# A change to a kernel

A Trainium2 kernel in raw Bass. Each change is traced through the code before it is run; then its result is given, and at the end why.

## The inputs

From the reference program:

~~~python
D_MODEL = 1024
BATCH = 1
SEQ = 512
DEPTH = 2
GRID_W = 64
CTX_LEN = 256
D_MIX = D_MODEL
GROUP_W = D_MIX // 4
HEAD_DIM = 64
NA_HEADS = GROUP_W // HEAD_DIM
NA_WIN_ROWS = 8
NA_WIN_COLS = 16
CONV_CH = GROUP_W
CONV_K = 31
GQA_Q_HEADS = GROUP_W // HEAD_DIM
GQA_KV_HEADS = GQA_Q_HEADS // 2
DIFF_HEADS = 4
DIFF_QK_DIM = GROUP_W // (2 * DIFF_HEADS)
DIFF_V_DIM = 2 * DIFF_QK_DIM
N_EXPERTS = 16
D_EXPERT = D_MODEL
EC_CAPACITY_FACTOR = 2
Q_BLOCK = 128
ROPE_BASE = 10000.0
EPS = 1e-6
IN_SPLITS = (
    NA_HEADS * HEAD_DIM, NA_HEADS * HEAD_DIM, NA_HEADS * HEAD_DIM,
    2 * CONV_CH,
    GQA_Q_HEADS * HEAD_DIM, GQA_KV_HEADS * HEAD_DIM, GQA_KV_HEADS * HEAD_DIM,
    2 * DIFF_HEADS * DIFF_QK_DIM, 2 * DIFF_HEADS * DIFF_QK_DIM, DIFF_HEADS * DIFF_V_DIM,
)
D_IN = sum(IN_SPLITS)
IN_OFFSETS = tuple(int(v) for v in np.cumsum(IN_SPLITS)[:-1])
kernel_name = "hybrid_parallel_group_diffusion_block"
~~~

The reference program's inputs, by name, type and shape:

~~~text
x: float32 [1, 512, 1024]
c: float32 [1, 1024]
ctx: float32 [1, 256, 1024]
c_ctx: float32 [1024]
norm1_g: float32 [2, 1024]
w_mod: float32 [2, 1024, 6144]
b_mod: float32 [2, 6144]
w_in: float32 [2, 1024, 2560]
na_rpb: float32 [2, 4, 15, 31]
conv_dw_w: float32 [2, 31, 256]
conv_dw_b: float32 [2, 256]
conv_ln_g: float32 [2, 256]
conv_ln_b: float32 [2, 256]
conv_pw_w: float32 [2, 256, 256]
conv_pw_b: float32 [2, 256]
gqa_qn_g: float32 [2, 64]
gqa_kn_g: float32 [2, 64]
diff_lq1: float32 [2, 32]
diff_lk1: float32 [2, 32]
diff_lq2: float32 [2, 32]
diff_lk2: float32 [2, 32]
diff_norm_g: float32 [2, 64]
w_out: float32 [2, 1024, 1024]
norm2_g: float32 [2, 1024]
w_router: float32 [2, 1024, 16]
w_gate: float32 [2, 16, 1024, 1024]
w_up: float32 [2, 16, 1024, 1024]
w_down: float32 [2, 16, 1024, 1024]
final_g: float32 [1024]
~~~

## The kernel

This version passes the check below. Parts that the changes do not touch are left out, as marked.

~~~python
from contextlib import ExitStack
import math
import numpy as np
import concourse.bass as bass
from concourse import mybir
F32 = mybir.dt.float32
ALU = mybir.AluOpType
ACT = mybir.ActivationFunctionType
AX = mybir.AxisListType
P = 128
D = 1024
KD = D // P
LAT, CTX = 512, 256
TOK = LAT + CTX
TL, TC = LAT // P, CTX // P
LAYERS = 2
GRID_W, ROWS = 64, LAT // 64
# ... lines 18 to 22 left out
E = 16
# ... lines 24 to 26 left out
BLK = 512
MOD_BLOCKS = 6 * D // BLK
IN_BLOCKS = 5
OUT_BLOCKS = D // BLK
# ... lines 31 to 33 left out
SMALL = {}
# ... lines 35 to 38 left out
    SMALL[_name] = (_at, _at + _n)
    _at += _n
SMALL_N = _at
# ... lines 42 to 57 left out
TAB_AT = ACC_AT + max(2 * ACCW, TOK + 2 * LAT)
TA_AT = TAB_AT + 4 * LAT
TB_AT = TA_AT + TOK
BIAS_DR = 14
BT_AT = WORK_AT
EX_AT = BT_AT + 4 * BIAS_DR * GRID_W
PT_AT = EX_AT + 3 * TOK
# ... lines 65 to 87 left out
def program(nc, a, out):
    ctx = ExitStack()
    with ctx:
# ... lines 91 to 96 left out
        small = sb("small", [P, LAYERS, SMALL_N])
# ... lines 98 to 100 left out
        cond_w = sb("cond_w", [P, KD, 32])
        mod = sb("mod", [P, LAYERS, 48, 2])
# ... lines 103 to 110 left out
        ps = ctx.enter_context(nc.psum_tensor("ps", [P, 8, 512], F32))
        route = nc.dram_tensor("route", [E, 2, TOK], F32, kind="Internal").ap()
        def view(at, *shape, parts=P):
            n = int(np.prod(shape))
            v = arena[0:parts, at:at + n]
            if len(shape) == 2:
                v = v.rearrange("p (a b) -> p a b", b=shape[1])
            if len(shape) == 3:
                v = v.rearrange("p (a b c) -> p a b c", b=shape[1], c=shape[2])
            return v
        def sm(l, name):
            lo, hi = SMALL[name]
            return small[:, l, lo:hi]
        def cst(name, parts=P):
            lo, hi = CONST[name]
            return const[0:parts, lo:hi]
# ... lines 127 to 137 left out
        rope_tmp = [view(ACC_AT + TOK + i * LAT, LAT) for i in range(2)]
        bt = view(BT_AT, 4, BIAS_DR * GRID_W)
        ex = view(EX_AT, 3, TOK)
        pt = view(PT_AT, TOK)
        qst = view(QST_AT, 16, P)
        pw = view(PW_AT, 2, 256)
        otok = view(OT_AT, TOK)
        utok = view(UTOK_AT, 6, D)
        gl, gc = view(GL_AT, TL, P), view(GC_AT, TC, 64)
        s_lat, s_ctx = view(SL_AT, LAT), view(SC_AT, CTX)
        yl, yc = view(YL_AT, D), view(YC_AT, D)
# ... lines 149 to 155 stand in the diff
        he = [view(HE_AT + i * KD * 64, KD, 64) for i in range(3)]
        h_tok = [view(HTOK_AT + i * 512, 512) for i in range(3)]
        filled = [ctx.enter_context(nc.semaphore(f"filled{s}")) for s in range(RING)]
        used = [ctx.enter_context(nc.semaphore(f"used{s}")) for s in range(RING)]
        names = ("loaded x_loaded stored cond_tanh cond_done mod_mm mod_cp mod_pk mod_ev self0 gain_done lam_dot lam_exp fin_mm fin_sq "
                 "fin_root fin_rinv fin_out").split()
        sig = {n: ctx.enter_context(nc.semaphore(n)) for n in names}
        SINCE = {}
        for names_, n_ in (("n1_sq n1_mm n1_pre n1_u n2_sq n2_mm n2_pre n2_u o_mm o_ev", 8), ("t_mm t_ev", 15),
                           ("v_mm v_ev", 18), ("z_done c_sq c_lin c_tanh c_pw c_out dn_sq dn_mm dn_root dn_done", 2),
# ... lines 166 to 171 left out
        def since(n, l):
            return l * SINCE[n]
# ... lines 174 to 176 left out
        ATTN = {"q_st": (10, 10), "s_mm": (16, 16), "s_max": (16, 16), "s_exp": (16, 16), "p_diff": (4, 4), "t_mm": (24, 12),
                "t_dve": (12, 12), "t_act": (12, 0), "o_mm": (12, 12), "o_ev": (12, 12), "y_mm": (2, 2), "y_ev": (2, 2),
# ... lines 179 to 183 left out
        for l in range(LAYERS):
            for n in per_layer:
                sig[n, l] = ctx.enter_context(nc.semaphore(f"{n}_{l}"))
# ... lines 187 to 216 stand in the diff
            return TOK if (l == 0 or kind == "k") else LAT
        HN = [(4, "q"), (5, "q"), (6, "k")]
# ... lines 219 to 240 left out
        def _(sp):
            sp.dma_start(cond[:], a["cond"]).then_inc(sig["loaded"], 16)
            sp.dma_start(const[:], a["const"]).then_inc(sig["loaded"], 16)
            sp.dma_start(small[:], a["small"]).then_inc(sig["loaded"], 16)
            def fill(n, src):
                s = n % RING
# ... lines 247 to 270 stand in the diff
            for k in range(KD):
                sp.wait_ge(sig["fin_out"], k + 1)
                sp.dma_start(out[:, k, :], u[:, k, 0:LAT]).then_inc(sig["stored"], 16)
            sp.wait_ge(sig["stored"], 16 * KD)
        @block.tensor
        def _(pe):
            def ready(n, p3=None):
                s = n % RING
                v = 16 * (n // RING + 1)
                pe.wait_ge(filled[s], v if p3 is None else p3 * 48 + v)
                return ring[:, s, :, :]
            def release(held, p3=0):
                if held:
# ... lines 284 to 315 stand in the diff
                    for t0, n, c in parts:
                        mm = pe.matmul(ps[:, c, 0:n], cst("ones_d"), ex[:, k % 2, t0:t0 + n],
                                       start=k == 0, stop=k == KD - 1)
                    mm.then_inc(sig[which + "_mm", l], 1)
            pe.wait_ge(sig["loaded"], 48)
            for l in range(LAYERS):
# ... lines 322 to 339 stand in the diff
                        kind, _, ct, _ = T_TILES[step[1]]
                        if nt >= 2:
                            pe.wait_ge(sig["t_ev", l], since("t_ev", l) + nt - 1)
                        b = 2 * (nt % 2)
                        halves = [(0, LAT, b)] + ([(LAT, CTX, b + 1)] if t_width(l, kind) > LAT else [])
                        for k in range(KD):
                            for t0, n, bb in halves:
                                mm = pe.matmul(ps[:, bb, 0:n], w[:, k, P * ct:P * ct + P], u[:, k, t0:t0 + n],
# ... lines 348 to 355 stand in the diff
                        if nv >= 2:
                            pe.wait_ge(sig["v_ev", l], since("v_ev", l) + nv - 1)
                        for k in range(KD):
                            if nv == 0:
                                pe.wait_ge(sig["n1_u", l], since("n1_u", l) + k + 1)
                            mm = pe.matmul(ps[:, 4 + nv % 2, 0:cn], u[:, k, P * t:P * t + P],
# ... lines 362 to 369 stand in the diff
                            for t0, n, c in pc:
                                s0 = t0 + (2 * HALO if c else 0)
                                mm = pe.matmul(ps[:, 6 + c, 0:n], cst("ones_c"), acc[:, j, s0:s0 + n],
                                               start=j == 0, stop=j == 1)
                        mm.then_inc(sig["c_mean", l], 1)
                    elif what == "c_var":
                        pe.wait_ge(sig["c_sq", l], since("c_sq", l) + 2)
                        for j in range(2):
                            for t0, n, c in pc:
                                mm = pe.matmul(ps[:, 6 + c, 0:n], cst("ones_c"), tmp[j][:, t0:t0 + n],
# ... lines 380 to 394 left out
                    elif what == "hn":
                        pe.wait_ge(sig["t_ev", l], since("t_ev", l) + len(T_TILES))
                        pe.wait_ge(sig["c_out", l], since("c_out", l) + 2)
                        for i, (tile, g) in enumerate(HN):
                            pe.wait_ge(sig["hn_sq", l], since("hn_sq", l) + i + 1)
                            wd = t_width(l, g)
                            for t0, n, c in parts_of(0)[:1 if wd == LAT else 2]:
                                mm = pe.matmul(ps[:, (0, 2, 6)[i] + c, 0:n], cst("ones_h"), hn_tmp[i][:, t0:t0 + n],
                                               start=True, stop=True)
                            mm.then_inc(sig["hn_mm", l], 1)
                    elif what == "rope":
                        i = step[1]
# ... lines 407 to 410 left out
                            pe.wait_ge(sig["rp_done", l], since("rp_done", l) + i - 1)
                        if i >= 4:
# ... lines 413 to 423 stand in the diff
                for kind in kinds(l):
                    s, s0 = at_sem, attn_since(l, kind)
# ... lines 426 to 429 left out
                    def outputs_transposed(it):
                        pe.wait_ge(s["o_ev"], s0["o_ev"] + it * 12 + 12)
                        for x in range(6):
                            mm = pe.transpose(ps[:, 6 + x // 4, P * (x % 4):P * (x % 4) + P],
                                              otok[:, P * x:P * x + P], cst("ident"))
                            if x in (3, 5):
                                mm.then_inc(s["y_mm"], 1)
                    def tile(it, first):
# ... lines 438 to 448 left out
                        for i in range(12):
# ... lines 450 to 460 left out
                            for x, kt in enumerate(ktiles):
                                if i and x == 4:
                                    pe.wait_ge(s["o_ev"], it * 12 + (s0["o_ev"] + i))
                                mm = pe.transpose(ps[:, 6 + x // 4, P * (x % 4):P * (x % 4) + P],
                                                  src[:, P * x:P * x + P], cst("ident"))
                                if x in (3, len(ktiles) - 1):
                                    mm.then_inc(s["t_mm"], 1)
# ... lines 468 to 473 left out
                            if i and not lat:
                                pe.wait_ge(s["o_ev"], it * 12 + (s0["o_ev"] + i))
# ... lines 476 to 479 left out
                            mm.then_inc(s["o_mm"], 1)
# ... lines 481 to 487 left out
                wp = parts_of(0)[:2 - l]
                for i in range(2):
                    pe.wait_ge(sig["dn_sq", l], since("dn_sq", l) + i + 1)
                    for t0, n, c in wp:
                        mm = pe.matmul(ps[:, 2 * i + c, 0:n], cst("ones_h"), ex[:, i, t0:t0 + n], start=True, stop=True)
# ... lines 493 to 516 stand in the diff
                for k in range(KD):
                    pe.wait_ge(sig["n2_u", l], since("n2_u", l) + k + 1)
                    for g in range(nt // 2):
                        mm = pe.matmul(ps[32 * g:32 * g + 32, 2, 0:256], wr[:, E * k:E * k + 32],
                                       u[:, k, 256 * g:256 * g + 256], start=k == 0, stop=k == KD - 1,
                                       tile_position=(0, 32 * g))
                mm.then_inc(sig["r_grp", l], 1)
                pe.wait_ge(sig["r_cpy", l], since("r_cpy", l) + 1)
                for x in range(2):
                    mm = pe.transpose(ps[:, 3, P * x:P * x + 16 * nt], rt[0:16 * nt, P * x:P * x + P],
                                      cst("ident", 16 * nt)[:, 0:16 * nt])
                mm.then_inc(sig["r_mm", l], 1)
                pe.wait_ge(sig["o_ev", l], since("o_ev", l) + 8)
                for x in range(2 * nt):
                    if x >= 2:
                        pe.wait_ge(sig["ut_ev", l], since("ut_ev", l) + x - 1)
                    for y in range(4):
                        mm = pe.transpose(ps[:, 4 + x % 2, P * y:P * y + P],
                                          u[:, 4 * (x % 2) + y, P * (x // 2):P * (x // 2) + P], cst("ident"))
                    mm.then_inc(sig["ut_mm", l], 1)
                pe.wait_ge(sig["r_aff", l], since("r_aff", l) + 1)
                for t in range(nt):
# ... lines 539 to 545 stand in the diff
                mm.then_inc(sig["r_ptr", l], 1)
                both = l == 0
                XW = 192 if both else P
                pe.wait_ge(sig["ut_ev", l], since("ut_ev", l) + 2 * nt)
                pe.wait_ge(sig["mod_ev"], 2 * MOD_BLOCKS)
                xe = [view(XE_AT + i * KD * 192, KD, XW) for i in range(2)]
# ... lines 552 to 569 left out
                def block_products(i, bank, cols, stationary, w):
                    for k in range(KD):
                        for c in range(2):
# ... lines 573 to 576 left out
                            for e in range(2):
                                g = 32 * (2 * c + e)
                                mm = pe.matmul(ps[g:g + 32, bank, cols:cols + 256], stationary(k, 2 + e),
                                               w[e][:, k, 256 * c:256 * c + 256], start=k == 0, stop=k == KD - 1,
                                               tile_position=(0, g))
                        if k == 1:
                            while held:
                                release(held.pop(0))
                    return mm
                pe.wait_ge(sig["e_clear", l], 1)
                gather(0, 0)
                with pe.Fori(0, PAIRS // 2) as pp:
# ... lines 589 to 595 stand in the diff
                            x0 = (0, 128, 64, 96)[i] if both else 64 * i
                            return xe[buf][:, k, x0:x0 + (64 if i < 2 else 32)]
                        def hidden(k, i):
                            return he[i][:, k, :] if i < 2 else he[2][:, k, 32 * (i - 2):32 * (i - 2) + 32]
                        def transpose_h(i):
                            pe.wait_ge(sig["e_h", l], pp * (2 * NI) + NI * half_p + i + 1)
                            for q in range(4):
                                mm = pe.transpose(ps[:, 2 * i, P * q:P * q + P], h_tok[i][:, P * q:P * q + P], cst("ident"))
                            mm.then_inc(sig["e_ht"], 1)
                        for x in range(4):
                            half, gu = x // 2, x % 2
                            w = []
                            for e in range(2):
# ... lines 609 to 612 left out
                                if not both:
                                    held = [(n, sig["e_gu", l], pp * 16 + 8 * half_p + 2 * x + e + 1)]
                            if x == 3:
                                transpose_h(0)
                            if both:
# ... lines 618 to 621 left out
                                held = [(n0 + 2 * x + e, sig["e_cgu"], pp * 8 + 4 * half_p + x + 1) for e in range(2)]
                        dn = 0
                        for dh in range(2):
                            w = []
                            for i in range(NI):
# ... lines 627 to 634 left out
                                if i == 2:
                                    held = [(n0 + 8 + 2 * dh + e, sig["e_dn", l], count) for e in range(2)]
                                elif not both:
                                    held = [(n, sig["e_dn", l], count)]
# ... lines 639 to 660 left out
        def _(act):
            act.wait_ge(sig["loaded"], 48)
            act.activation(cond_t[:], cond[:], ACT.Tanh, scale=0.5).then_inc(sig["cond_tanh"], 1)
            def norm(which, l, parts):
                for k in range(KD):
                    if k >= 2:
                        act.wait_ge(sig[which + "_mm", l], since(which + "_mm", l) + k - 1)
                    if which == "n2":
                        act.wait_ge(sig["o_ev", l], since("o_ev", l) + k + 1)
# ... lines 670 to 674 left out
                act.activation(ex[:, 2, 0:t1], bank2(0, t1), ACT.Sqrt, bias=cst("eps")).then_inc(sig[which + "_root", l], 1)
# ... lines 676 to 682 left out
            for l in range(LAYERS):
                if l == 0:
                    act.wait_ge(sig["x_loaded"], 16)
                    act.wait_ge(sig["lam_dot"], 2 * LAYERS)
# ... lines 687 to 689 left out
                nt = nv = 0
                pc = parts_of(0)[:2 - l]
                wc = pc[-1][0] + pc[-1][1]
                for step in P_STEPS:
                    what = step[0]
                    if what == "t":
# ... lines 696 to 698 left out
                        act.wait_ge(sig["t_mm", l], since("t_mm", l) + nt + 1)
# ... lines 700 to 708 left out
                    elif what == "v":
                        _, _, cn, v0 = V_COLS[step[1]]
                        act.wait_ge(sig["v_mm", l], since("v_mm", l) + nv + 1)
# ... lines 712 to 721 left out
                    elif what == "c_var":
                        act.wait_ge(sig["c_var", l], since("c_var", l) + 1)
                        act.activation(tmp[2][:, 0:wc], bank2(6, wc), ACT.Sqrt,
                                       bias=cst("eps")).then_inc(sig["c_root", l], 1)
# ... lines 726 to 732 left out
                    elif what == "c_pw":
                        co = step[1]
                        act.wait_ge(sig["c_pw", l], since("c_pw", l) + co + 1)
                        act.activation(conv_y[:, co, 0:wc], bank2(6, wc), ACT.Identity, scale=0.5,
                                       bias=sm(l, "pw_b")[:, co:co + 1]).then_inc(sig["c_out", l], 1)
# ... lines 738 to 741 left out
                    elif what == "hn":
                        for i, (tile, g) in enumerate(HN):
                            wd = t_width(l, g)
                            act.wait_ge(sig["hn_mm", l], since("hn_mm", l) + i + 1)
                            act.activation(hn_tmp[i][:, 0:wd], bank2((0, 2, 6)[i], wd), ACT.Sqrt,
                                           bias=cst("eps")).then_inc(sig["hn_root", l], 1)
                act.wait_ge(sig["v_mm", l], since("v_mm", l) + nv)
                act.activation(u[:, 2:4, 0:wc], conv_y[:, :, 0:wc], ACT.Copy).then_inc(sig["c_y", l], 1)
                for kind in kinds(l):
# ... lines 751 to 761 left out
                    def tile(it, first):
                        def exp(j):
# ... lines 764 to 772 left out
                        for i in range(12):
                            if lat:
                                act.wait_ge(s["t_mm"], it * 24 + (s0["t_mm"] + 2 * i + 2))
# ... lines 776 to 786 left out
                for i in range(2):
                    act.wait_ge(sig["dn_mm", l], since("dn_mm", l) + i + 1)
                    act.activation(ex[:, i, 0:wc], bank2(2 * i, wc), ACT.Sqrt, bias=cst("eps")).then_inc(sig["dn_root", l], 1)
                act.wait_ge(sig["dn_done", l], since("dn_done", l) + 2)
                norm("n2", l, parts_of(l, True))
                nt = TL + (TC if l == 0 else 0)
                act.wait_ge(sig["r_cp", l], since("r_cp", l) + 1)
                act.activation(lg[:, 0:nt, :], lg[:, 0:nt, :], ACT.Exp).then_inc(sig["r_exp", l], 1)
# ... lines 795 to 799 left out
                act.activation(afft[:, 0:P * nt], psf[0:E, 0:P * nt], ACT.Copy, scale=0.5).then_inc(sig["r_afft", l], 1)
# ... lines 801 to 809 left out
                act.wait_ge(sig["ut_ev", l], since("ut_ev", l) + 2 * nt)
# ... lines 811 to 850 left out
            for k in range(KD):
                act.wait_ge(sig["e_acc", LAYERS - 1], 8 * (PAIRS - 1) + k + 1)
# ... lines 853 to 856 left out
            act.activation(ex[:, 2, 0:LAT], ps[:, 0, :], ACT.Sqrt, bias=cst("eps")).then_inc(sig["fin_root"], 1)
        @block.vector
        def _(dve):
            selfs = {}
            def link(ins, key):
                selfs[key] = selfs.get(key, 0) + 1
                ins.then_inc(sig[key], 1)
                dve.wait_ge(sig[key], selfs[key])
            dve.wait_ge(sig["loaded"], 48)
            for l in range(LAYERS):
                lv = sm(l, "lam").rearrange("p (a b) -> p a b", b=DQ)
                for i in range(2):
                    dve.tensor_tensor_reduce(ex[:, i, 0:DQ], lv[:, 2 * i, :], lv[:, 2 * i + 1, :], 1.0, 0.0, ALU.mult,
                                             ALU.add, lam[:, 2 * l + i:2 * l + i + 1]).then_inc(sig["lam_dot"], 1)
                    dve.wait_ge(sig["lam_dot"], 2 * l + i + 1)
            dve.wait_ge(sig["cond_tanh"], 1)
            link(dve.scalar_tensor_tensor(cond[:], cond_t[:], 1.0, cond[:], ALU.add, ALU.mult), "self0")
            link(dve.tensor_scalar(cond[:], cond[:], 0.5, None, ALU.mult), "self0")
            dve.tensor_copy(cond_w[:, :, :].rearrange("p k (r c) -> p k r c", c=2),
                            cond[:].unsqueeze(2).to_broadcast([P, KD, 16, 2])).then_inc(sig["cond_done"], 1)
            dve.wait_ge(sig["lam_exp"], 1)
            for l in range(LAYERS):
# ... lines 879 to 894 stand in the diff
                                         ALU.mult).then_inc(sig["gain_done"], 1)
                dve.wait_ge(sig["gain_done"], 2 * l + i + 1)
# ... lines 897 to 904 left out
                                                        ex[:, 2, t0:t0 + n], ALU.mult, ALU.mult)
                    last.then_inc(sig[which + "_pre", l], 1)
# ... lines 907 to 913 stand in the diff
                    make_gain(l, 1)
# ... lines 915 to 920 stand in the diff
                    dve.wait_ge(sig["t_ev", l], since("t_ev", l) + place("t", 6 + j) + 1)
                    for t0, n, c in pc:
                        z0 = t0 + HALO + (2 * HALO if c else 0)
                        last = dve.scalar_tensor_tensor(z[:, j, z0:z0 + n], th[:, j, t0:t0 + n], 1.0, a_raw[:, j, t0:t0 + n],
                                                        ALU.add, ALU.mult)
                    last.then_inc(sig["z_done", l], 1)
                n = ACCW if l == 0 else LAT
                taps = sm(l, "taps").rearrange("p (j t) -> p j t", t=TAPS)
                dve.wait_ge(sig["z_done", l], since("z_done", l) + 2)
                for j in range(2):
                    dve.tensor_scalar(acc[:, j, 0:n], z[:, j, 0:n], taps[:, j, 0:1], sm(l, "dw_b")[:, j:j + 1], ALU.mult,
                                      ALU.add).then_inc(sig["tap", l], 1)
                with dve.Fori(1, TAPS) as i:
                    for j in range(2):
                        dve.wait_ge(sig["tap", l], i * 2 + j - 1)
                        dve.scalar_tensor_tensor(acc[:, j, 0:n], z[:, j, bass.ds(i, n)], taps[:, j, bass.ds(i, 1)],
                                                 acc[:, j, 0:n], ALU.mult, ALU.add).then_inc(sig["tap", l], 1)
# ... lines 938 to 971 left out
                for i, (tile, _, tb) in enumerate(ROPE):
# ... lines 973 to 975 left out
                    link(dve.tensor_tensor(qk[:, tile, 0:LAT], qk[:, tile, 0:LAT], tab[:, tb, :], ALU.mult), me)
                    dve.wait_ge(sig["rp_done", l], since("rp_done", l) + i + 1)
# ... lines 978 to 984 stand in the diff
                    s, s0 = at_sem, attn_since(l, kind)
                    lat = kind == "lat"
                    k0, kn, trips = (0, TOK, TL) if lat else (LAT, CTX, TC)
                    SELF = (4 if lat else 0) + 12 + 8
                    def tile(it):
# ... lines 990 to 1008 left out
                        def difference(i):
                            j1 = last_score[i]
                            j0 = j1 - 1
                            dve.wait_ge(s["s_exp"], it * 16 + (s0["s_exp"] + j1 + 1))
# ... lines 1013 to 1020 left out
                        for i in range(12):
                            n = LAT if lat else CTX
                            dve.wait_ge(s["t_mm"], it * (24 if lat else 12) + (s0["t_mm"] + (2 if lat else 1) * i + 1))
# ... lines 1024 to 1031 left out
                            dve.wait_ge(s["o_mm"], it * 12 + (s0["o_mm"] + i + 1))
                            o0 = HD * (i % 2)
                            dve.tensor_scalar(otok[:, HD * i:HD * i + HD], ps[:, 7, o0:o0 + HD], rsum[:, j:j + 1], None,
                                              ALU.mult).then_inc(s["o_ev"], 1)
# ... lines 1036 to 1043 left out
                wc = TOK if l == 0 else LAT
                for i in range(2):
                    dve.wait_ge(sig["dn_root", l], since("dn_root", l) + i + 1)
# ... lines 1047 to 1053 stand in the diff
                                                        mod[:, l, 16 + i, c:c + 1], h[:, i, t0:t0 + n], ALU.mult, ALU.add)
                    last.then_inc(sig["o_ev", l], 1)
                dve.wait_ge(sig["o_ev", l], since("o_ev", l) + 8)
                norm("n2", l, parts_of(l, True))
                nt = TL + (TC if l == 0 else 0)
                dve.wait_ge(sig["r_grp", l], since("r_grp", l) + 1)
                dve.tensor_copy(rt[0:16 * nt, :], ps[0:16 * nt, 2, 0:256]).then_inc(sig["r_cpy", l], 1)
                dve.wait_ge(sig["r_mm", l], since("r_mm", l) + 1)
                lgv = lg[:, 0:nt, :]
# ... lines 1063 to 1075 left out
                wt = P * nt
# ... lines 1077 to 1083 left out
                for t0, n, cap in groups:
                    link(dve.tensor_tensor_scan(cum[:, t0:t0 + n], wrk[:, t0:t0 + n], wrk[:, t0:t0 + n], 0.0, ALU.add,
                                                ALU.max), me)
# ... lines 1087 to 1093 stand in the diff
                dve.wait_ge(sig["r_ptr", l], since("r_ptr", l) + 1)
                link(dve.tensor_copy(ptok[:, 0:nt, 0:E], ps[:, 3, 0:E * nt].rearrange("p (t e) -> p t e", e=E)), me)
                def one_hot(cnt, off):
                    dve.wait_ge(sig["e_xmm", l], cnt * 8)
                    last = dve.tensor_tensor(gl[:, :, :].rearrange("p t (e j) -> p t e j", j=64),
                                             cst("iota").unsqueeze(1).unsqueeze(1).to_broadcast([P, TL, 2, 64]),
                                             ptok[:, 0:TL, bass.ds(off, 2)].unsqueeze(3).to_broadcast([P, TL, 2, 64]),
                                             ALU.is_equal)
                    if both:
                        last = dve.tensor_tensor(gc[:, :, :].rearrange("p t (e j) -> p t e j", j=32),
                                                 cst("iota")[:, 0:32].unsqueeze(1).unsqueeze(1).to_broadcast([P, TC, 2, 32]),
# ... lines 1105 to 1145 left out
        def _(pool):
            for l in range(LAYERS):
# ... lines 1148 to 1156 left out
                for kind in kinds(l):
# ... lines 1158 to 1168 left out
                    if kind == "lat":
                        pool.wait_ge(sig["bias_ld", l], since("bias_ld", l) + 16)
                        btv = bt[:, :, :].rearrange("p h (m w) -> p (h m) w", w=GRID_W)
                        pool.tensor_tensor(btv, btv, cst("mask").unsqueeze(1).to_broadcast([P, 4 * BIAS_DR, GRID_W]),
                                           ALU.add).then_inc(sig["bias_done", l], 1)
# ... lines 1174 to 1177 left out
                nt = TL + (TC if l == 0 else 0)
# ... lines 1179 to 1182 left out
                pool.dma_start(route[:, 0, 0:P * nt], pos[:, 0:P * nt]).then_inc(sig["r_store", l], 16)
                pool.dma_start(route[:, 1, 0:P * nt], afft[:, 0:P * nt]).then_inc(sig["r_store", l], 16)
# ... lines 1185 to 1229 left out
def kernel(x, c, ctx, c_ctx, norm1_g, w_mod, b_mod, w_in, na_rpb, conv_dw_w, conv_dw_b, conv_ln_g, conv_ln_b,
# ... lines 1231 to 1234 left out
    L = LAYERS
# ... lines 1236 to 1245 left out
    small = np.zeros((P, L, SMALL_N), np.float32)
# ... lines 1247 to 1292 left out
~~~

## The check

Each version is built for the chip and then run in the instruction-level simulator with its race detector on. The run must end, and the outputs must be finite and agree with the reference within bounds. A version can fail by a data race, a semaphore race, a deadlock, NaN or inf, wrong values, a read of memory that it has not written, or a refusal by the build. The simulator fills memory that was never written with NaN and refuses most reads of bytes that still belong to an earlier tile.

## Change 1, to the kernel above

~~~diff
--- before.py
+++ after.py
@@ -149,7 +149,8 @@
         pbl, pbc = view(PBL_AT, 2, LAT), view(PBC_AT, 2, CTX)
         ptok = view(PTOK_AT, 6, E + 2)
         rt = view(CUM_AT, 256)
-        mod_tok = [view(EX_AT + i * 256, 256) for i in range(2)]
+        MOD_TOK = {"": [view(EX_AT + i * 256, 256) for i in range(2)], "in": [view(TA_AT, 256), view(TB_AT, 256)],
+                   "out": [view(PT_AT + i * 256, 256) for i in range(2)]}
         lg = view(LG_AT, 6, E)
         afft, wrk = view(AFFT_AT, TOK, parts=E), view(WRK_AT, TOK, parts=E)
         cum, pos = view(CUM_AT, TOK, parts=E), view(POS_AT, TOK, parts=E)
@@ -187,30 +188,39 @@
         def parts_of(l, second=False):
             both = [(0, LAT, 0), (LAT, CTX, 1)]
             return both[:1] if (l and second) else both
-        at = {"mod0a": 0}
-        at["in0"] = at["mod0a"] + 4
-        at["mod0b"] = at["in0"] + IN_BLOCKS
-        at["out0"] = at["mod0b"] + MOD_BLOCKS - 4
-        at["mod1"] = at["out0"] + OUT_BLOCKS
-        at["exp0"] = at["mod1"] + MOD_BLOCKS
-        at["in1"] = at["exp0"] + 6 * E
-        at["out1"] = at["in1"] + IN_BLOCKS
-        at["exp1"] = at["out1"] + OUT_BLOCKS
+        IN_ORDER = (1, 2, 0, 3, 4)
+        STREAM = [("mod", m) for m in range(4)] + [("in", 0, 0)] + [("mod", m) for m in (4, 5)]
+        STREAM += [("in", 0, 1)] + [("mod", m) for m in (6, 7)] + [("in", 0, b) for b in (2, 3, 4)]
+        STREAM += [("mod", m) for m in range(8, MOD_BLOCKS)]
+        STREAM += [("out", 0, 0)] + [("mod", m) for m in (12, 13)] + [("out", 0, 1)]
+        STREAM += [("mod", m) for m in range(14, 2 * MOD_BLOCKS)]
+        STREAMS = [STREAM, [("in", 1, b) for b in range(IN_BLOCKS)] + [("out", 1, b) for b in range(OUT_BLOCKS)]]
+        at, n_at = {}, 0
+        for l in range(LAYERS):
+            for key in STREAMS[l]:
+                at[key] = n_at
+                n_at += 1
+            at["exp", l] = n_at
+            n_at += 6 * E
         T_TILES = [("nq", 0, 0, 0), ("nq", 0, 1, 1), ("k", 0, 2, 2), ("k", 0, 3, 3),
                    ("a", 1, 2, 0), ("a", 1, 3, 1), ("g", 2, 0, 0), ("g", 2, 1, 1),
                    ("q", 2, 2, 4), ("q", 2, 3, 5), ("k", 3, 0, 6),
                    ("dq", 3, 2, 7), ("dq", 3, 3, 8), ("k", 4, 0, 9), ("k", 4, 1, 10)]
         V_COLS = [(1, 0, 256, 0), (3, 128, 128, 256), (4, 256, 256, 384)]
-        IN_ORDER = (1, 2, 0, 3, 4)
         def values(i):
             return [("v", i, t) for t in range(TL + TC)]
-        P_STEPS = [("blk", 0)] + values(0) + [("t", 4), ("t", 5)]
-        P_STEPS += [("blk", 1)] + [("t", i) for i in (6, 7, 8, 9)]
+        v = values(0)
+        P_STEPS = [("blk", 0), v[0], v[1], ("mod", 4), v[2], ("pick", 4), v[3], ("mod", 5), v[4], ("pick", 5), v[5],
+                   ("t", 4), ("t", 5)]
+        P_STEPS += [("blk", 1), ("t", 6), ("mod", 6), ("t", 7), ("pick", 6), ("mod", 7), ("pick", 7), ("t", 8), ("t", 9)]
         P_STEPS += [("blk", 2)] + [("t", i) for i in (0, 1, 2, 3)]
         P_STEPS += [("blk", 3), ("t", 10), ("c_mean",)] + values(1)[:3] + [("c_sq",)] + values(1)[3:5] + [("c_var",)]
         P_STEPS += values(1)[5:] + [("t", 11), ("c_tanh",), ("t", 12), ("c_pw", 0)]
         P_STEPS += [("blk", 4), ("t", 13), ("c_pw", 1), ("hn_sq",), ("t", 14), values(2)[0], ("hn",)]
         P_STEPS += [x for i, v in enumerate(values(2)[1:]) for x in (v, ("rope", i))] + [("rope", 5), ("rope", 6)]
+        OUT_STEPS = [[("g", 0), ("mod", 12), ("g", 1), ("pick", 12), ("g", 2), ("mod", 13), ("g", 3), ("pick", 13), ("g", 4),
+                      ("mod", 14), ("g", 5), ("pick", 14), ("g", 6), ("mod", 15), ("g", 7), ("pick", 15)],
+                     [("g", i) for i in range(KD)]]
         def place(kind, i):
             return max(n for n, x in enumerate([x for x in P_STEPS if x[0] == kind]) if x[1] == i)
         def t_width(l, kind):
@@ -247,24 +257,18 @@
                 if n >= RING:
                     sp.wait_ge(used[s], n // RING)
                 sp.dma_start(ring[:, s, :, :], src).then_inc(filled[s], 16)
+            sp.dma_start(h[:], a["x"]).then_inc(sig["x_loaded"], 16)
             for l in range(LAYERS):
-                if l == 0:
-                    sp.dma_start(h[:], a["x"]).then_inc(sig["x_loaded"], 16)
-                    for j in range(4):
-                        fill(at["mod0a"] + j, a["w_mod"][0, j])
-                for j in range(IN_BLOCKS):
-                    fill(at[f"in{l}"] + j, a["w_in"][l, IN_ORDER[j]])
-                if l == 0:
-                    for j in range(MOD_BLOCKS - 4):
-                        fill(at["mod0b"] + j, a["w_mod"][0, 4 + j])
-                for j in range(OUT_BLOCKS):
-                    fill(at[f"out{l}"] + j, a["w_out"][l, j])
-                if l == 0:
-                    for j in range(MOD_BLOCKS):
-                        fill(at["mod1"] + j, a["w_mod"][1, j])
+                for key in STREAMS[l]:
+                    if key[0] == "mod":
+                        fill(at[key], a["w_mod"][key[1] // MOD_BLOCKS, key[1] % MOD_BLOCKS])
+                    elif key[0] == "in":
+                        fill(at[key], a["w_in"][l, IN_ORDER[key[2]]])
+                    else:
+                        fill(at[key], a["w_out"][l, key[2]])
                 with sp.Fori(0, PAIRS) as p:
                     for j in range(12):
-                        n = at[f"exp{l}"] + j
+                        n = at["exp", l] + j
                         s = n % RING
                         sp.wait_ge(used[s], p * 3 + n // RING)
                         sp.dma_start(ring[:, s, :, :], a["w_exp"][l, p, j]).then_inc(filled[s], 16)
@@ -284,32 +288,36 @@
                     n, sem, count = held
                     pe.wait_ge(sem, count)
                     pe.sem_inc(used[n % RING], 1)
-            def modulation(l, j0, j1, n0):
-                def pick(j):
-                    pe.wait_ge(sig["mod_cp"], l * MOD_BLOCKS + j + 1)
-                    for x in range(2):
-                        mm = pe.matmul(ps[:, 6 + j % 2, 256 + 4 * x:260 + 4 * x], mod_tok[j % 2][:, P * x:P * x + P],
-                                       cst("pick"), start=True, stop=True)
-                    mm.then_inc(sig["mod_pk"], 1)
-                held = None
-                for j in range(j0, j1):
-                    w = ready(n0 + j - j0)
-                    m = l * MOD_BLOCKS + j
-                    if m >= 2:
-                        pe.wait_ge(sig["mod_ev"], m - 1)
-                    for k in range(KD):
-                        for c in range(2):
-                            g = 2 * c + k % 2
-                            mm = pe.matmul(ps[32 * g:32 * g + 32, 6 + j % 2, 0:256], cond_w[:, k, :],
-                                           w[:, k, 256 * c:256 * c + 256], start=k < 2, stop=k >= KD - 2,
-                                           tile_position=(0, 32 * g))
-                    mm.then_inc(sig["mod_mm"], 1)
-                    if j > j0:
-                        pick(j - 1)
-                    release(held)
-                    held = (n0 + j - j0, sig["mod_mm"], m + 1)
-                release(held)
-                pick(j1 - 1)
+            owed = []
+            def pay():
+                while owed:
+                    release(owed.pop(0))
+            def mod_products(m, bank):
+                w = ready(at["mod", m])
+                if m >= 2:
+                    pe.wait_ge(sig["mod_ev"], m - 1)
+                for k in range(KD):
+                    for c in range(2):
+                        g = 2 * c + k % 2
+                        mm = pe.matmul(ps[32 * g:32 * g + 32, bank + m % 2, 0:256], cond_w[:, k, :],
+                                       w[:, k, 256 * c:256 * c + 256], start=k < 2, stop=k >= KD - 2,
+                                       tile_position=(0, 32 * g))
+                mm.then_inc(sig["mod_mm"], 1)
+                pay()
+                owed.append((at["mod", m], sig["mod_mm"], m + 1))
+            def mod_pick(m, bank, place=""):
+                pe.wait_ge(sig["mod_cp"], m + 1)
+                for x in range(2):
+                    mm = pe.matmul(ps[:, bank + m % 2, 256 + 4 * x:260 + 4 * x], MOD_TOK[place][m % 2][:, P * x:P * x + P],
+                                   cst("pick"), start=True, stop=True)
+                mm.then_inc(sig["mod_pk"], 1)
+            def modulation(ms):
+                for m in ms:
+                    mod_products(m, 6)
+                    if m > ms[0]:
+                        mod_pick(m - 1, 6)
+                pay()
+                mod_pick(ms[-1], 6)
             def norm_sum(which, l, parts, ks=range(KD)):
                 for k in ks:
                     pe.wait_ge(sig[which + "_sq", l], since(which + "_sq", l) + k + 1)
@@ -322,18 +330,19 @@
                 norm_sum("n1", l, parts_of(l))
                 if l == 0:
                     pe.wait_ge(sig["cond_done"], 1)
-                    modulation(0, 0, 4, at["mod0a"])
+                    modulation(range(4))
                 else:
                     pe.wait_ge(sig["e_acc", 0], 8 * PAIRS)
                 nt = nv = 0
                 pc = parts_of(0)[:2 - l]
-                held = now = None
+                now = None
                 for step in P_STEPS:
                     what = step[0]
                     if what == "blk":
                         blk = step[1]
-                        held = now
-                        w = ready(at[f"in{l}"] + blk)
+                        if now:
+                            owed.append(now)
+                        w = ready(at["in", l, blk])
                         if blk == 0:
                             pe.wait_ge(sig["n1_root", l], since("n1_root", l) + 1)
                     elif what == "t":
@@ -348,8 +357,8 @@
                                                start=k == 0, stop=k == KD - 1)
                         mm.then_inc(sig["t_mm", l], 1)
                         nt += 1
-                        release(held)
-                        held, now = None, (at[f"in{l}"] + blk, sig["t_mm", l], since("t_mm", l) + nt)
+                        pay()
+                        now = (at["in", l, blk], sig["t_mm", l], since("t_mm", l) + nt)
                     elif what == "v":
                         _, c0, cn, _ = V_COLS[step[1]]
                         t = step[2]
@@ -362,8 +371,12 @@
                                            w[:, k, c0:c0 + cn], start=k == 0, stop=k == KD - 1)
                         mm.then_inc(sig["v_mm", l], 1)
                         nv += 1
-                        release(held)
-                        held, now = None, (at[f"in{l}"] + blk, sig["v_mm", l], since("v_mm", l) + nv)
+                        pay()
+                        now = (at["in", l, blk], sig["v_mm", l], since("v_mm", l) + nv)
+                    elif what == "mod" and l == 0:
+                        mod_products(step[1], 6)
+                    elif what == "pick" and l == 0:
+                        mod_pick(step[1], 6, "in")
                     elif what == "c_mean":
                         pe.wait_ge(sig["tap", l], 2 * TAPS)
                         for j in range(2):
@@ -413,11 +426,12 @@
                             pe.wait_ge(sig["hn_done", l], since("hn_done", l) + i - 3)
                         pe.matmul(ps[:, 2 * (i % 2), :], cst(perm), qk[:, tile, 0:LAT], start=True,
                                   stop=True).then_inc(sig["rp_mm", l], 1)
+                pay()
                 release(now)
                 pe.wait_ge(sig["hn_root", l], since("hn_root", l) + 3)
                 pe.wait_ge(sig["v_ev", l], since("v_ev", l) + nv)
                 if l == 0:
-                    modulation(0, 4, MOD_BLOCKS, at["mod0b"])
+                    modulation(range(8, MOD_BLOCKS))
                 pe.wait_ge(sig["rp_add", l], since("rp_add", l) + 7)
                 if l == 0:
                     pe.wait_ge(sig["mod_ev"], MOD_BLOCKS)
@@ -493,24 +507,29 @@
                     mm.then_inc(sig["dn_mm", l], 1)
                 pe.wait_ge(sig["dn_done", l], since("dn_done", l) + 2)
                 pe.wait_ge(sig["c_y", l], since("c_y", l) + 1)
-                held = None
-                for blk in range(OUT_BLOCKS):
-                    w = ready(at[f"out{l}"] + blk)
-                    for ct in range(4):
-                        i = 4 * blk + ct
-                        if i >= 2:
-                            pe.wait_ge(sig["o_ev", l], since("o_ev", l) + i - 1)
-                        for k in range(KD):
-                            for t0, n, c in wp:
-                                mm = pe.matmul(ps[:, 4 + 2 * (i % 2) + c, 0:n], w[:, k, P * ct:P * ct + P],
-                                               u[:, k, t0:t0 + n], start=k == 0, stop=k == KD - 1)
-                        mm.then_inc(sig["o_mm", l], 1)
-                        release(held)
-                        held = None
-                        if i >= 2:
-                            norm_sum("n2", l, wp, [i - 2])
-                    held = (at[f"out{l}"] + blk, sig["o_mm", l], since("o_mm", l) + 4 * blk + 4)
-                release(held)
+                for what, i in OUT_STEPS[l]:
+                    if what == "mod":
+                        mod_products(i, 2)
+                        continue
+                    if what == "pick":
+                        mod_pick(i, 2, "out")
+                        continue
+                    blk, ct = i // 4, i % 4
+                    if ct == 0:
+                        w = ready(at["out", l, blk])
+                    if i >= 2:
+                        pe.wait_ge(sig["o_ev", l], since("o_ev", l) + i - 1)
+                    for k in range(KD):
+                        for t0, n, c in wp:
+                            mm = pe.matmul(ps[:, 4 + 2 * (i % 2) + c, 0:n], w[:, k, P * ct:P * ct + P],
+                                           u[:, k, t0:t0 + n], start=k == 0, stop=k == KD - 1)
+                    mm.then_inc(sig["o_mm", l], 1)
+                    pay()
+                    if ct == 3:
+                        owed.append((at["out", l, blk], sig["o_mm", l], since("o_mm", l) + i + 1))
+                    if i >= 2:
+                        norm_sum("n2", l, wp, [i - 2])
+                pay()
                 norm_sum("n2", l, wp, [KD - 2, KD - 1])
                 nt = TL + (TC if l == 0 else 0)
                 wr = small[:, l, SMALL["router"][0]:SMALL["b_mod"][1]]
@@ -539,7 +558,7 @@
                     mm = pe.transpose(ps[0:E, t // 4, P * (t % 4):P * (t % 4) + P], lg[:, t, :], cst("ident"))
                 mm.then_inc(sig["r_tr", l], 1)
                 if l == 0:
-                    modulation(1, 0, MOD_BLOCKS, at["mod1"])
+                    modulation(range(16, 2 * MOD_BLOCKS))
                 pe.wait_ge(sig["r_pos", l], since("r_pos", l) + 1)
                 for t in range(nt):
                     mm = pe.transpose(ps[:, 3, E * t:E * t + E], pos[:, P * t:P * t + P], cst("ident", E)[:, 0:E])
@@ -589,7 +608,7 @@
                     for half_p in range(2):
                         buf = half_p
                         pe.wait_ge(sig["e_xev", l], pp * 16 + (half_p + 1) * 8)
-                        n0 = at[f"exp{l}"] + 12 * half_p
+                        n0 = at["exp", l] + 12 * half_p
                         held = []
                         ht0 = pp * (2 * NI) + (l * 3 * PAIRS + NI * half_p)
                         def tokens(k, i):
@@ -879,16 +898,21 @@
                 link(dve.tensor_tensor(lam[:, 2 * l:2 * l + 1], lam[:, 2 * l + 1:2 * l + 2], lam[:, 2 * l:2 * l + 1],
                                        ALU.subtract), "self0")
                 link(dve.tensor_scalar(lam[:, 2 * l:2 * l + 1], lam[:, 2 * l:2 * l + 1], -LAM_INIT[l], None, ALU.add), "self0")
-            def modulation(l, j0, j1):
-                bm = sm(l, "b_mod").rearrange("p (b c) -> p b c", c=2)
-                for j in range(j0, j1):
-                    dve.wait_ge(sig["mod_mm"], l * MOD_BLOCKS + j + 1)
-                    dve.tensor_copy(mod_tok[j % 2], ps[:, 6 + j % 2, 0:256]).then_inc(sig["mod_cp"], 1)
-                    dve.wait_ge(sig["mod_pk"], l * MOD_BLOCKS + j + 1)
-                    dve.tensor_tensor(mod[:, l, 4 * j:4 * j + 4, :].rearrange("p (c x) d -> p x c d", x=2),
-                                      ps[:, 6 + j % 2, 256:264].rearrange("p (x c d) -> p x c d", x=2, c=2),
-                                      bm[:, 4 * j:4 * j + 4, :].rearrange("p (c x) d -> p x c d", x=2),
-                                      ALU.add).then_inc(sig["mod_ev"], 1)
+            bm = small[:, :, SMALL["b_mod"][0]:SMALL["b_mod"][1]].rearrange("p l (b c) -> p l b c", c=2)
+            def mod_copy(m, bank, place=""):
+                dve.wait_ge(sig["mod_mm"], m + 1)
+                dve.tensor_copy(MOD_TOK[place][m % 2], ps[:, bank + m % 2, 0:256]).then_inc(sig["mod_cp"], 1)
+            def mod_add(m, bank):
+                l, j = m // MOD_BLOCKS, m % MOD_BLOCKS
+                dve.wait_ge(sig["mod_pk"], m + 1)
+                dve.tensor_tensor(mod[:, l, 4 * j:4 * j + 4, :].rearrange("p (c x) d -> p x c d", x=2),
+                                  ps[:, bank + m % 2, 256:264].rearrange("p (x c d) -> p x c d", x=2, c=2),
+                                  bm[:, l, 4 * j:4 * j + 4, :].rearrange("p (c x) d -> p x c d", x=2),
+                                  ALU.add).then_inc(sig["mod_ev"], 1)
+            def modulation(ms):
+                for m in ms:
+                    mod_copy(m, 6)
+                    mod_add(m, 6)
             def make_gain(l, i):
                 g = sm(l, ("norm1", "norm2")[i]).rearrange("p (k c) -> p k c", c=2)
                 dve.scalar_tensor_tensor(gain[:, i, :, :], mod[:, l, 24 * i + 8:24 * i + 16, :], 1.0, g, ALU.add,
@@ -907,7 +931,7 @@
             for l in range(LAYERS):
                 me = ("self", l)
                 if l == 0:
-                    modulation(0, 0, 4)
+                    modulation(range(4))
                     dve.wait_ge(sig["mod_ev"], 4)
                 make_gain(l, 0)
                 if l:
@@ -915,6 +939,13 @@
                 norm("n1", l, parts_of(l))
                 link(dve.tensor_scalar(qn_s[:, 0:1], sm(l, "qn"), HD ** -0.5, None, ALU.mult), me)
                 link(dve.tensor_scalar(qn_s[:, 1:2], sm(l, "dn"), 1.0 - LAM_INIT[l], None, ALU.mult), me)
+                if l == 0:
+                    steps = [x for x in P_STEPS if x[0] in ("mod", "pick")]
+                    for what, m in steps:
+                        if what == "mod":
+                            mod_copy(m, 6, "in")
+                        else:
+                            mod_add(m, 6)
                 pc = parts_of(0)[:2 - l]
                 dve.wait_ge(sig["z_zero", l], since("z_zero", l) + 1)
                 for j in range(2):
@@ -978,7 +1009,7 @@
                     dve.tensor_tensor(qk[:, tile, 0:LAT], qk[:, tile, 0:LAT], t, ALU.add).then_inc(sig["rp_add", l], 1)
                     dve.wait_ge(sig["rp_add", l], since("rp_add", l) + i + 1)
                 if l == 0:
-                    modulation(0, 4, MOD_BLOCKS)
+                    modulation(range(8, MOD_BLOCKS))
                     dve.wait_ge(sig["mod_ev"], MOD_BLOCKS)
                     make_gain(0, 1)
                 for kind in kinds(l):
@@ -1047,7 +1078,13 @@
                     link(dve.reciprocal(ex[:, i, 0:wc], ex[:, i, 0:wc]), me)
                     dve.scalar_tensor_tensor(u[:, 6 + i, 0:wc], u[:, 6 + i, 0:wc], qn_s[:, 1:2], ex[:, i, 0:wc], ALU.mult,
                                              ALU.mult).then_inc(sig["dn_done", l], 1)
-                for i in range(8):
+                for what, i in OUT_STEPS[l]:
+                    if what == "mod":
+                        mod_copy(i, 2, "out")
+                        continue
+                    if what == "pick":
+                        mod_add(i, 2)
+                        continue
                     dve.wait_ge(sig["o_mm", l], since("o_mm", l) + i + 1)
                     for t0, n, c in parts_of(0)[:2 - l]:
                         last = dve.scalar_tensor_tensor(h[:, i, t0:t0 + n], ps[:, 4 + 2 * (i % 2) + c, 0:n],
@@ -1087,7 +1124,7 @@
                 link(dve.tensor_tensor(pos[:, 0:wt], cum[:, 0:wt], wrk[:, 0:wt], ALU.mult), me)
                 dve.tensor_scalar(pos[:, 0:wt], pos[:, 0:wt], -1.0, None, ALU.add).then_inc(sig["r_pos", l], 1)
                 if l == 0:
-                    modulation(1, 0, MOD_BLOCKS)
+                    modulation(range(16, 2 * MOD_BLOCKS))
                     dve.wait_ge(sig["mod_ev"], 2 * MOD_BLOCKS)
                 both = l == 0
                 dve.wait_ge(sig["e_clear", l], 1)
~~~

### Trace

**1. The hunks in order.**
- `MOD_TOK`: three scratch pairs, at EX (`""`), at TA/TB (`"in"`) and at PT (`"out"`), 256 columns each.
- `STREAM`/`at`: new ring order for the `mod`, `in` and `out` blocks.
- `P_STEPS`, `OUT_STEPS`: modulation 4 to 7 moves into projection blocks 0 and 1; 12 to 15 moves into the layer 0 output projection.
- SP: fills follow `STREAMS`.
- PE: the `owed`/`pay` list, `mod_products`, `mod_pick`; banks 6/7 in projection, 2/3 in output.
- PE: the remaining blocks run as `range(8, 12)` and `range(16, 24)`.
- PE: `at["exp", l]` keys.
- DVE: `bm`, `mod_copy`, `mod_add`, called in matching places.

**2. Numbering.** MOD_BLOCKS = 6*1024/512 = 12, so m runs 0..23. Layer 0 places mod0-3 at n=0-3, in0 4, mod4 5, mod5 6, in1 7, mod6 8, mod7 9, in2-4 10-12, mod8-11 13-16, out0 17, mod12 18, mod13 19, out1 20, and mod14-23 21-30. The expert base is 31. The old sum is 4+5+8+2+12 = 31, the same. Layer 1 keeps in, out, exp. The expert loop's `p * 3` over 12 fills implies RING = 4, so expert slots and counts are unchanged. SP fills in `STREAM` order, and PE consumes mod0-3, blk0, mod4, mod5, blk1, mod6, mod7, blk2-4, mod8-11, out0, mod12, mod13, out1, mod14 and onward. The orders agree.

**3. Can the ring deadlock in projection?** Fill n waits for release of n-4.
- mod6 (n=8, slot 0) needs in0 (n=4). At `("blk", 1)`, `owed.append(now)` holds in0 with the count of t5. The `pay()` after tile 6 releases it, and `("mod", 6)` follows that tile.
- in1 (7) needs mod3, paid by the first `modulation`.
- mod7 (9) needs mod4 (5), paid after v2.
- in2 (10) needs mod5 (6), paid after v4.
- in3 (11) needs in1 (7), paid after the first tile of blk2.
- in4 (12) needs mod6, paid after tile 7.
- mod8 (13) needs mod7 (9), paid at tile 8.
- mod9 (14) needs in2, paid in blk3. mod10 (15) needs in3, paid in blk4.
- mod11 (16) needs in4 (12), released by `pay()` then `release(now)` after the loop.

Every release precedes the `ready` that depends on it.

**4. The ring in the output projection.** out0 (17) needs mod8, mod12 (18) needs mod9, mod13 (19) needs mod10 and out1 (20) needs mod11; all are paid by the end of `modulation(range(8, MOD_BLOCKS))`. The tight one is mod14 (21), which needs out0. `if ct == 3` appends out0 at i=3, `pay()` at i=4 releases it, and mod14 comes after g4. mod15 (22) needs mod12, paid at g1. mod16 (23) needs mod13, paid at g3. mod17 (24) needs out1, appended at g7 and paid by the `pay()` after the loop. No cycle.

**5. Is a slot released while still read?** Each `owed` entry carries the count of its block's last product: `m + 1` on `mod_mm`, or `since + i + 1` on `o_mm`. For projection blocks, `now` is overwritten by each later t or v, so the last product sets the count. `release` waits before `sem_inc`. PE matmuls complete in program order by the Trainium skill's tensor-engine page, so the count covers every read of the block.

**6. PE and DVE handshake in projection.** PE at mod4 waits `mod_ev` >= 3, which the first four supply. DVE, after norm n1, waits `mod_mm` >= 5. Does DVE block something PE needs before mod4? PE's v0 needs `n1_u` 1..8, whose DVE part (`n1_pre`) precedes the new waits. The v and t products are awaited on ACT, so their evacuation proceeds without DVE. DVE then copies 4, pick4 waits `mod_cp` >= 5, and DVE adds on `mod_pk` >= 5. Middle trip: mod6 waits `mod_ev` >= 5, given by add 4. Last: mod7 waits 6, and pick7 waits `mod_cp` >= 8. DVE follows the same mod/pick order. `z_done` comes afterwards and needs `z_zero` and t_ev of tiles 6 and 7. PE's first wait on `tap` is at blk3. Closed.

**7. The output handshake.** Both engines walk `OUT_STEPS[0]`. PE g2 waits `o_ev` >= 1, which DVE gave at g0. `norm_sum` k=0 needs ACT's square, which needs `o_ev` 1. mod12 waits `mod_ev` >= 11 after 12 was already awaited. mod14 waits 13, given by DVE's add 12 before its g2. mod15 waits 14, given by add 13 before DVE's g4. Layer 1's list has only g steps.

**8. PSUM in projection.** Tiles use banks 0-3 and values use 4-5. mod4-7 use 6,7,6,7. pick writes columns 256:264 with `start=True`, clearing bits over the bank, but only after `mod_cp` says the products were copied; nothing later accumulates onto those products. The next products on that bank wait for the add through `mod_ev`. c_mean is the first other user of 6/7, and it waits `tap` for 2*TAPS. Taps are issued after add 7 on DVE, a strict FIFO queue by the skill's PSUM page, and the tap semaphore comes from later DVE engine instructions. Also, `z_done`'s link to `t_ev` does not disturb that order.

**9. PSUM in output.** g uses 4-7, the n2 sum 0-1, and mod12-15 use 2,3. The earlier dn use of banks 2/3 is read by ACT before `dn_root`, and PE waits `dn_done` 2. The router then writes bank 2 after all `n2_u`, which hang on DVE's n2 pre step, issued after add 15. Bank 3 comes later still. No collision.

**10. Scratch `"out"`.** PT_AT = EX_AT + 3*TOK, so columns PT..PT+511 lie outside `ex`, which n2 squares use while mod12-15 run. `pt` is TOK = 768 wide, so 512 fit. Attention is over by then: PE's first output product follows `dn_done`, and mod_copy 12 waits `mod_mm` 13. Whether Pool touches that range then stands in left-out lines.

**11. Scratch `"in"`.** TA and TB are TOK apart, so 256 columns fit each. Might norm n1 still use them? mod_copy 4 waits `mod_mm` >= 5. PE issues mod4 after v0, which waited for all eight `n1_u`, so any n1 use is finished. Could `a_raw` or `th` lie there and be overwritten by copies 6/7 after tiles 4-7 are written? Their view lines are left out, so this stays undecided; no printed line puts them there. Reuse of TA by copy 6 follows pick4, because mod6 waited `mod_ev` >= 5 and that add waited `mod_pk`. Later DVE writers follow `mod_pk` 8.

**12. Data and indices.** `bm[:, l, 4*j:4*j+4, :]` has the former shape; splitting the last dim of the `small` slice is a plain stride. Parity m%2 equals j%2 since 12 is even. Gate columns 16-23 come from m=4,5; n2 shift 24-31 from 6,7; gain 32-39 from 8,9. All are covered by the `mod_ev` 12 wait. Layer 1's m=12..23 are covered by 24. `mod_tok` row sums via `cst("pick")` are unchanged. The comprehension's `v` does not leak into the list `v`. ACT's printed branches ignore `mod` and `pick`.

**13. Weighing.** No printed line shows a fault. The riskiest access is `mod_copy` into TA/TB during projection: its n1 side is closed by v0's `n1_u` waits ahead of mod4, and its conv side rests on left-out views. The tight ring slot, mod14 behind out0, is closed by `pay()` at g4. The forecast is a pass, with the remaining doubt in arena aliasing.

Verdict before the run: it passes the check (chance of passing: 86 in 100).

### Result

The version passed the check.

## Why change 1 passed

A near version deadlocked:

~~~text
DeadlockException: Deadlock detected!
simulate(): machine quiescent with 23 timeline(s) still parked — deadlock:
  core 0 I-5837: parked on SemWait { wait: SyncWait { sync_type: semaphore, id: 136, ant_name: Some("t_mm"), wait_mode: sem_ge_imm, wait_value: Some(3), wait_reg: None }, receive_overhead_ns: 8 }
  core 0 I-608: parked on SemWait { wait: SyncWait { sync_type: semaphore, id: 100, ant_name: Some("filled0"), wait_mode: sem_ge_imm, wait_value: Some(48), wait_reg: None }, receive_overhead_ns: 12 }
[cut]
~~~

From that version to this one (the hunks that bear on the fault; 4 others are left out):

~~~diff
--- before.py
+++ after.py
@@ -190,9 +190,9 @@
             return both[:1] if (l and second) else both
         IN_ORDER = (1, 2, 0, 3, 4)
-        STREAM = [("mod", m) for m in range(4)] + [("in", 0, 0)] + [("mod", m) for m in (4, 5, 6)]
-        STREAM += [("in", 0, 1)] + [("mod", m) for m in (7, 8, 9)] + [("in", 0, b) for b in (2, 3, 4)]
-        STREAM += [("mod", m) for m in (10, 11)]
-        STREAM += [("out", 0, 0)] + [("mod", m) for m in (12, 13, 14)] + [("out", 0, 1)]
-        STREAM += [("mod", m) for m in range(15, 2 * MOD_BLOCKS)]
+        STREAM = [("mod", m) for m in range(4)] + [("in", 0, 0)] + [("mod", m) for m in (4, 5)]
+        STREAM += [("in", 0, 1)] + [("mod", m) for m in (6, 7)] + [("in", 0, b) for b in (2, 3, 4)]
+        STREAM += [("mod", m) for m in range(8, MOD_BLOCKS)]
+        STREAM += [("out", 0, 0)] + [("mod", m) for m in (12, 13)] + [("out", 0, 1)]
+        STREAM += [("mod", m) for m in range(14, 2 * MOD_BLOCKS)]
         STREAMS = [STREAM, [("in", 1, b) for b in range(IN_BLOCKS)] + [("out", 1, b) for b in range(OUT_BLOCKS)]]
         at, n_at = {}, 0
@@ -212,7 +212,6 @@
         v = values(0)
         P_STEPS = [("blk", 0), v[0], v[1], ("mod", 4), v[2], ("pick", 4), v[3], ("mod", 5), v[4], ("pick", 5), v[5],
-                   ("mod", 6), ("t", 4), ("pick", 6), ("t", 5)]
-        P_STEPS += [("blk", 1), ("mod", 7), ("mod", 8), ("t", 6), ("pick", 7), ("pick", 8), ("mod", 9), ("t", 7),
-                    ("pick", 9), ("t", 8), ("t", 9)]
+                   ("t", 4), ("t", 5)]
+        P_STEPS += [("blk", 1), ("t", 6), ("mod", 6), ("t", 7), ("pick", 6), ("mod", 7), ("pick", 7), ("t", 8), ("t", 9)]
         P_STEPS += [("blk", 2)] + [("t", i) for i in (0, 1, 2, 3)]
         P_STEPS += [("blk", 3), ("t", 10), ("c_mean",)] + values(1)[:3] + [("c_sq",)] + values(1)[3:5] + [("c_var",)]
@@ -220,7 +219,7 @@
         P_STEPS += [("blk", 4), ("t", 13), ("c_pw", 1), ("hn_sq",), ("t", 14), values(2)[0], ("hn",)]
         P_STEPS += [x for i, v in enumerate(values(2)[1:]) for x in (v, ("rope", i))] + [("rope", 5), ("rope", 6)]
-        OUT_STEPS = [[("g", 0), ("mod", 12), ("g", 1), ("pick", 12), ("mod", 13), ("g", 2), ("pick", 13), ("mod", 14),
-                      ("g", 3), ("pick", 14), ("g", 4), ("mod", 15), ("g", 5), ("pick", 15), ("mod", 16), ("g", 6),
-                      ("pick", 16), ("mod", 17), ("g", 7), ("pick", 17)], [("g", i) for i in range(KD)]]
+        OUT_STEPS = [[("g", 0), ("mod", 12), ("g", 1), ("pick", 12), ("g", 2), ("mod", 13), ("g", 3), ("pick", 13), ("g", 4),
+                      ("mod", 14), ("g", 5), ("pick", 14), ("g", 6), ("mod", 15), ("g", 7), ("pick", 15)],
+                     [("g", i) for i in range(KD)]]
         def place(kind, i):
             return max(n for n, x in enumerate([x for x in P_STEPS if x[0] == kind]) if x[1] == i)
~~~

The place most likely to break is the ring, because a block's release can sit in `owed` while PE already waits for a later block. At `("blk", 1)` PE runs `owed.append(now)` and then `w = ready(at["in", l, blk])`. The release of `in0` comes only at the `pay()` after the next product.

In this version `in0` is fill 4 and `in1` is fill 7. Fill 7 needs only mod3, already released. mod6 is fill 8 and does need `in0`, but `("t", 6)` stands before `("mod", 6)`, so its `pay()` comes first.

The near version put mod4, mod5 and mod6 between the two blocks, making `in1` fill 8. SP could not refill slot 0 until `in0` was released, and PE could not release it until fill 8 arrived. The message fits: `filled0` at 48 is 16 * (8 // 4 + 1), and `t_mm` at 3 is tile 6, the first of block 1. The assignment of the two parked instructions to PE and ACT is likely, since the message names no engine.

The near `out1` also stood four fills after `out0`, with `ready` before `pay()`, so it would have met the same cycle (not run). Here it is three. The rule comes from the code: `used[s]` at `n // RING`.

On a chip. No chip run of this version is shown, and a pass in the simulator leaves that open.

The trace in hindsight. The forecast was right. Step 3 decided it by pairing each fill with the fill four before; step 4 did the same for the output blocks, and its numbers recount correctly.

Step 9 is false where it says "The router then writes bank 2 after all `n2_u`". The first router product waits only for `since("n2_u", l) + 1`; those of the eighth `k` wait for + 8. By step 9's own ordering of n2 after add 15, the bank remains protected.

RING = 4 in step 2 was inferred from `p * 3`; the near message's 48 agrees. Steps 10 and 11 rested on left-out Pool, `a_raw` and `th` lines. The pass settles those doubts for the simulator only.

To carry over. When blocks are reordered in a ring whose releases are deferred, pair each fill n with n - RING and check that the earlier block's release is issued before PE's `ready(n)`, not merely queued in a list that is paid after it.
